# Trunk of gated feed-forward, S5 state-space and MoBA attention phases

A Trainium2 kernel in Tile, and a series of changes to it. Each change is traced through the code, then its result is given.

The kernel runs a list of phases over 256 rows of width 1024. `Stream` loads weights on `nc.sync` into three `raw` buffers and splits each half into `hi` and `lo` parts on ScalarE and VectorE, and PE multiplies them as three products. While the first feed-forward phase runs, `tables` builds the S5 tables and stores them to DRAM scratch; `ld_a`, `ld_e` and `ld_b` load them back block by block. In `s5`, `t1h` multiplies two blocks in two halves on 64-row groups into PSUM tiles `S`, `rot` scans them on VectorE, `y_out` forms the outputs, and `glu` sums eight products per block into four `acc` banks that reuse the banks of `S[0]` to `S[3]`. Tile places the semaphores and hands out slots, and a small ScalarE copy into `order` stands between the two halves of `t1h`.

## The inputs

The reference program's inputs, by name, type and shape:

~~~text
x: float32 [1, 256, 1024]
ffn_norm: float32 [2, 2, 1024]
ffn_w_gate: float32 [2, 2, 1024, 2816]
ffn_w_up: float32 [2, 2, 1024, 2816]
ffn_w_down: float32 [2, 2, 2816, 1024]
mix_norm: float32 [2, 1024]
s5_w_in: float32 [1, 1024, 1024]
s5_a_re: float32 [1, 64, 64]
s5_a_im: float32 [1, 64, 64]
s5_log_dt: float32 [1, 64]
s5_b_re: float32 [1, 64, 64, 16]
s5_b_im: float32 [1, 64, 64, 16]
s5_c_re: float32 [1, 64, 16, 64]
s5_c_im: float32 [1, 64, 16, 64]
s5_d: float32 [1, 1024]
s5_w_glu: float32 [1, 1024, 1024]
s5_w_out: float32 [1, 1024, 1024]
moba_w_qkv: float32 [1, 1024, 3072]
moba_q_norm: float32 [1, 128]
moba_k_norm: float32 [1, 128]
moba_w_out: float32 [1, 1024, 1024]
~~~

## The kernel

This version passes the check below. Parts that the changes do not touch are left out, as marked.

~~~python
import math
from contextlib import ExitStack
import numpy as np
import concourse.bass as bass
import concourse.tile as tile
from concourse import mybir
from concourse._compat import with_exitstack
F32 = mybir.dt.float32
F32R = mybir.dt.float32r
AF = mybir.ActivationFunctionType
OP = mybir.AluOpType
AX = mybir.AxisListType
D = 1024
SEQ = 256
DFF = 2816
NJ = DFF // 256
HEADS = 8
EPS = 1e-6
RAW = 3
HB = 9
NEG = -3.0e38
TWO_PI = 2.0 * math.pi
MAGIC = 12582912.0
XO = {'f00': 0, 's5': 0, 'g': 48, 'f01': 56, 'f10': 48, 'moba': 0, 'f11': 48}
AO = (72, 72, 72, 72)
OO = 72
LOADS, C_AT, E_AT, B_AT, DENSE, LAG, PACE, AGE = (22, 24, 26, 28), 44, 26, 36, 0.46, 12, 4.0, 8.0
class Stream:
# ... lines 29 to 45 left out
    def dmas(self):
        while self.nd < len(self.units) and (self.nd < RAW or self.nd - RAW in self.freed):
            t = self.rp.tile([128, 2048], F32, name="raw", tag="raw", bufs=RAW)
            self.units[self.nd][1](t)
            self.raw[self.nd] = t
            self.issued[self.nd] = self.clock()
            self.nd += 1
    def free_raw(self, u):
        self.freed.add(u)
        self.dmas()
    def can(self):
        return self.ns < len(self.halves) and self.halves[self.ns][0] < self.nd and bool(self.slots)
    def split(self):
# ... lines 59 to 62 left out
        hi = self.hp.tile([128, 1024], F32R, name="whi", tag=f"whi{slot}", bufs=1)
        lo = self.hp.tile([128, 1024], F32R, name="wlo", tag=f"wlo{slot}", bufs=1)
        gains = self.units[u][2]
        if gains is None:
            n = 512 if self.ns == 0 else 1024
            for a in range(0, 1024, n):
                c = slice(a, a + n)
                nc.scalar.activation(hi[:, c], r[:, c], AF.Copy)
                nc.vector.tensor_tensor(lo[:, c], r[:, c], hi[:, c].bitcast(F32), op=OP.subtract)
        else:
            for a in range(2):
                c = slice(a * 512, a * 512 + 512)
                g = self.gT[:, gains + 2 * i + a:gains + 2 * i + a + 1]
                nc.scalar.activation(hi[:, c], r[:, c], AF.Identity, scale=g)
                nc.vector.scalar_tensor_tensor(lo[:, c], r[:, c], g, hi[:, c].bitcast(F32),
                                               op0=OP.mult, op1=OP.subtract)
        self.hl[self.ns] = (hi, lo, slot)
        self.ns += 1
        if i == 1:
            self.free_raw(u)
    def old(self, u):
        return not self.aged or self.clock() - self.issued[u] >= AGE
    def pump(self, n=1):
        while n > 0 and self.can() and self.old(self.halves[self.ns][0]):
            self.split()
            n -= 1
    def get(self, u, i):
        s = self.first[u] + i
        while self.ns <= s:
            assert self.can(), (s, self.ns, self.nd)
            self.split()
        return self.hl[s][:2]
    def release(self, u, i):
        s = self.first[u] + i
        self.slots.append(self.hl.pop(s)[2])
@with_exitstack
def trunk_kernel(ctx: ExitStack, tc, x, ffn_norm, ffn_w_gate, ffn_w_up, ffn_w_down, mix_norm,
# ... lines 100 to 104 left out
    cp = ctx.enter_context(tc.tile_pool(name="const", bufs=1))
    rp = ctx.enter_context(tc.tile_pool(name="raws", bufs=RAW))
    hp = ctx.enter_context(tc.tile_pool(name="hl", bufs=HB))
    xp = ctx.enter_context(tc.tile_pool(name="xt", bufs=1))
    sp = ctx.enter_context(tc.tile_pool(name="small", bufs=2))
    fp = ctx.enter_context(tc.tile_pool(name="ffn", bufs=2))
    pp = ctx.enter_context(tc.tile_pool(name="ps", bufs=1, space=bass.MemoryType.PSUM))
    dp = ctx.enter_context(tc.tile_pool(name="scratch", bufs=1, space=bass.MemoryType.DRAM))
    def psM():
        return pp.tile([128, 512], F32, name="pM", tag="M", bufs=2)
    def psR():
        return pp.tile([128, 512], F32, name="pR", tag="R", bufs=2)
    def psA(i):
        return pp.tile([128, 512], F32, name=f"pA{i}", tag=f"A{i}", bufs=1)
    mm = nc.tensor.matmul
    NB = 8
    EW = 2 * 4 * 65
    dA = [dp.tile([128, 1024], F32, name=f"dA_{b}") for b in range(NB)]
    dE = [dp.tile([128, 4 * EW], F32, name=f"dE_{b}") for b in range(2)]
    dB = [dp.tile([128, 1536], F32, name=f"dB_{b}") for b in range(NB)]
    units = []
    where = {}
    GAIN = {"f00": None, "f01": 8, "f10": 16, "f11": 24, "s5": 32, "moba": 40}
    def add(key, load, gains=None):
        where[key] = len(units)
        units.append((key, load, gains))
# ... lines 131 to 143 left out
    def ld_rows(w, r0):
        def f(t):
            nc.sync.dma_start(t.rearrange("p (k c) -> p k c", c=1024),
                              w[r0:r0 + 256, :].rearrange("(k p) c -> p k c", p=128))
        return f
    def ld_cols(w, r0, c0):
        def f(t):
            nc.sync.dma_start(t.rearrange("p (k c) -> p k c", c=512),
                              w[r0:r0 + 512, c0:c0 + 512].rearrange("(k p) c -> p k c", p=128))
        return f
    def ffn_units(tag, l, i):
        for j in range(NJ + 1):
            if j < NJ:
                for a in range(2):
                    add((tag, "g", j, a), ld_gu(l, i, j, a, 2 if j == 0 else 4),
                        GAIN[tag] and GAIN[tag] + 4 * a)
            if j:
                add((tag, "d", j - 1), ld_rows(ffn_w_down[l, i], (j - 1) * 256))
# ... lines 162 to 169 left out
    QKV = [("k", 0), ("q", 0), ("k", 1), ("q", 1), ("v", 0), ("v", 1)]
    QOFF = {"q": 0, "k": 1024, "v": 2048}
    def moba_units():
        for kind, hh in QKV:
            for a in range(2):
                add((kind, hh, a), ld_cols(moba_w_qkv[0], a * 512, QOFF[kind] + hh * 512), GAIN["moba"] + 4 * a)
        for b in range(4):
            add(("mo", b), ld_rows(moba_w_out[0], b * 256))
    for ph in phases:
        if ph[0] == "f":
            ffn_units(ph, int(ph[1]), int(ph[2]))
        elif ph == "s5":
            s5_units()
        else:
            moba_units()
    ones = cp.tile([128, 128], F32, name="ones")
    nc.gpsimd.memset(ones, 1.0)
    def warm(func):
        w = sp.tile([128, 1], F32, name="warm", tag="warm", bufs=1)
        nc.scalar.activation(w, ones[:, 0:1], func)
    cst = cp.tile([128, 320], F32, name="cst")
# ... lines 191 to 195 left out
    gn = cp.tile([32, 128], F32, name="gn")
    gm2 = cp.tile([16, 128], F32, name="gm2")
    h2 = cp.tile([128, 2, D], F32, name="h2")
    h = [h2[:, t, :] for t in range(2)]
    xn = [hp.tile([128, D], F32, name="xn", tag=tag, bufs=1) for tag in (f"whi{HB - 1}", f"wlo{HB - 1}")]
    def ld_x(c, n):
        for t in range(2):
            nc.sync.dma_start(xn[t][:, c:c + n], x[0, t * 128:(t + 1) * 128, c:c + n])
    def ld_h(s):
        nc.sync.dma_start(h2[s * 32:s * 32 + 32, :, :],
                          bass.AP(tensor=x.tensor, offset=x.offset + s * D,
                                  ap=[[4 * D, 32], [128 * D, 2], [1, D]]))
    def rows(t, s, n):
        return [(t * 128 + s) * D + n * 512, [[4 * D, 32], [1, 512]]]
# ... lines 210 to 213 left out
    if "s5" in phases:
        rho = cp.tile([128, 32], F32, name="rho")
        tstack, lstack, xstack = ExitStack(), ExitStack(), ExitStack()
        tabp = tstack.enter_context(tc.tile_pool(name="tab", bufs=1))
        scn = tabp.tile([32, 2, 128], F32, name="scn")
        ldt = tabp.tile([32, 2], F32, name="ldt")
        dnat = tabp.tile([32, 32], F32, name="dnat")
# ... lines 221 to 225 left out
    gT = cp.tile([128, 48], F32, name="gT")
    st.gT = gT
    def gains():
        ps = psR()
        nc.tensor.transpose(ps[:, 0:32], gn, ident[0:32, 0:32])
        nc.vector.tensor_copy(gT[:, 0:32], ps[:, 0:32])
    def more_loads():
        nc.sync.dma_start(gm2, mix_norm.rearrange("l (k p) -> (l k) p", p=128))
        nc.sync.dma_start(cst[:, 128:320], consts[:, 128:320])
    def more_gains():
        ps = psR()
        nc.tensor.transpose(ps[:, 0:16], gm2, ident[0:16, 0:16])
        nc.vector.tensor_copy(gT[:, 32:48], ps[:, 0:16])
    X = {}
    XP = [xp]
    Rr = {}
    def rsq(o, v, n):
        e = sp.tile([128, n], F32, name="rs_e", tag=f"rs_e{n}", bufs=2)
        nc.gpsimd.tensor_tensor(o, v, nhalf[:, 0:n], op=OP.pow)
        nc.gpsimd.tensor_tensor(e, o, o, op=OP.mult)
        nc.gpsimd.tensor_tensor(e, e, v, op=OP.mult)
        nc.gpsimd.tensor_scalar(e, e, -0.5, 1.5, op0=OP.mult, op1=OP.add)
        nc.gpsimd.tensor_tensor(o, o, e, op=OP.mult)
    nhalf = cp.tile([128, 8], F32, name="nhalf")
    nc.gpsimd.memset(nhalf, -0.5)
    SS = {}
    def home(pool, ph):
        xa = pool.tile([128, 4224], F32R, name="xa")
        v = xa[:, XO[ph]:XO[ph] + 4096].rearrange("p (i k c) -> p i k c", i=2, c=256)
        return v[:, 0], v[:, 1]
    def prep(t, n, ph, sq=True):
# ... lines 257 to 265 left out
        xh, xl = (X[p][:, n * 4:n * 4 + 4, t * 128:t * 128 + 128] for p in "hl")
        nc.scalar.activation(xh, pv, AF.Copy)
        nc.vector.tensor_tensor(xl, pv, xh.bitcast(F32), op=OP.subtract)
        if sq:
            squares(t, n)
    def squares(t, n):
        if n == 0:
            SS[t] = sp.tile([128, 2], F32, name="ss", tag="ss", bufs=4)
        hh = h[t][:, n * 512:(n + 1) * 512]
        sq = sp.tile([128, 512], mybir.dt.bfloat16, name="sq", tag="sq", bufs=1)
        nc.scalar.activation(sq, hh, AF.Square, accum_out=SS[t][:, n:n + 1])
        if n == 1:
            v = sp.tile([128, 1], F32, name="ms", tag="ms", bufs=4)
            nc.gpsimd.tensor_tensor(v, SS[t][:, 0:1], SS[t][:, 1:2], op=OP.add)
            nc.gpsimd.tensor_scalar(v, v, 1.0 / D, EPS, op0=OP.mult, op1=OP.add)
            r = sp.tile([128, 1], F32, name="rr", tag="rr", bufs=4)
            rsq(r, v, 1)
            Rr[t] = r
    RP = [None]
    def diag_of_r():
        for t in range(2):
            Rr["diag", t] = RP[0].tile([128, 128], F32, name="rdiag", tag="rdiag", bufs=2)
            nc.vector.tensor_scalar(Rr["diag", t], ident, Rr[t], None, op0=OP.mult)
    def rows_of_r():
        ps = psR()
        for t in range(2):
            mm(ps[:, t * 128:(t + 1) * 128], ones, Rr["diag", t], start=True, stop=True)
        Rr["row"] = RP[0].tile([128, 256], F32, name="rrow", tag="rrow", bufs=1)
        nc.vector.tensor_copy(Rr["row"], ps[:, 0:256])
    def finish(t, n, acc, scale):
        hh = h[t][:, n * 512:(n + 1) * 512]
        nc.vector.scalar_tensor_tensor(hh, acc, scale, hh, op0=OP.mult, op1=OP.add)
    def boundary(nxt, parts, acc, scale, mid=None, pumps=()):
        if nxt is not None and nxt[0] == "f":
            order = [(0, 0), (1, 0), (0, 1), (1, 1)]
        else:
            order = [(0, 0), (0, 1), (1, 0), (1, 1)]
        for i in range(2):
            for part in parts[:-1]:
                part(*order[i])
            if mid is not None and i == 0:
                mid()
        for i, (t, n) in enumerate(order):
            for part in parts[-1:] if i < 2 else parts:
                part(t, n)
            finish(t, n, acc[2 * t + n], scale)
            if nxt is None:
                store(t, n)
            elif i:
                prep(*order[i - 1], nxt)
            if i in pumps:
                st.pump()
    def entry_hooks(ph):
        return {2: [lambda: prep(1, 1, ph)]}
    def mm3(o, xh, xl, wh, wl, start, stop):
        mm(o, xh, wh, start=start, stop=False)
        mm(o, xh, wl, start=False, stop=False)
        mm(o, xl, wh, start=False, stop=stop)
# ... lines 324 to 348 left out
    def store(t, n):
        hh = h[t][:, n * 512:(n + 1) * 512]
        for s in range(4):
            off, ap = rows(t, s, n)
            (nc.sync, nc.scalar)[s % 2].dma_start(bass.AP(tensor=out.tensor, offset=out.offset + off, ap=ap),
                                                  hh[s * 32:s * 32 + 32])
    def ffn(tag, nxt, hooks, fill, to_rows, to_columns):
        V = nc.vector
        acc = [None] * 4
        AT, AC = {}, {}
# ... lines 359 to 392 left out
        def gated(j, t, ps, pumps=1):
            sg = fp.tile([128, 512], F32, name="sg", tag="gr", bufs=2)[:, 0:256]
            nc.scalar.activation(sg, ps[:, 0:256], AF.Silu, scale=Rr[t])
            if (j, t) != (L, 1):
                st.pump(pumps)
            AC[t] = fp.tile([128, 256], F32, name="act", bufs=2)
            V.scalar_tensor_tensor(AC[t], ps[:, 256:512], Rr[t], sg, op0=OP.mult, op1=OP.mult)
        def tr(j, t):
            if t == 0:
                AT[j] = []
                for i, n in enumerate(("ah", "al")):
                    o = AO[2 * i + j % 2]
                    a2 = fp.tile([128, 640], F32R, name=n, bufs=2)
# ... lines 406 to 411 left out
            ah, al = (x[:, :, t * 128:t * 128 + 128] for x in AT[j])
            nc.scalar.activation(ah, pv, AF.Copy)
            V.tensor_tensor(al, pv, ah.bitcast(F32), op=OP.subtract)
        def dn(j, f):
            u = where[tag, "d", j]
# ... lines 417 to 425 left out
        L = NJ - 1
        for j in range(NJ):
# ... lines 428 to 430 left out
            gu(j, 0, {1: [to_rows], 3: [to_columns], 4: [lambda: gated(0, 0, p0[0], 0)], 5: [lambda: gated(0, 1, p0[1], 0)],
                      7: [lambda: tr(0, 0)]} if j == 1 else {6: [lambda: tr(j - 1, 1)]})
            if j > 1:
                dn(j - 2, 1)
            gu(j, 1, {1: [lambda: tr(0, 1)] if j == 1 else [], 6: [lambda: tr(j, 0)]})
            if j:
                dn(j - 1, 0)
        def part(j, f):
            return lambda t, n: bank_mm(acc, t, n, *AT[j], where[tag, "d", j], [f], False, (j, f) == (L, 1))
# ... lines 440 to 443 left out
    def ffn_w(tag, nxt, entry):
        V = nc.vector
        acc = [None] * 4
        AT = {}
# ... lines 448 to 468 left out
        def act(j, f, ps):
            gr = fp.tile([128, 2, 256], F32, name="gr", bufs=2)
            V.tensor_tensor(gr, ps.rearrange("p (i c) -> p i c", i=2),
                            Rr["row"][:, None, :].to_broadcast([128, 2, 256]), op=OP.mult)
            sg = fp.tile([128, 256], F32, name="sg", bufs=1)
# ... lines 474 to 476 left out
            a = fp.tile([128, 256], F32, name="act", bufs=2)
            V.tensor_tensor(a, gr[:, 1, :], sg, op=OP.mult)
            if f == 0:
                AT[j] = []
                for i, n in enumerate(("ah", "al")):
                    o = AO[2 * i + j % 2]
                    a2 = fp.tile([128, 640], F32R, name=n, bufs=2)
                    AT[j].append(a2[:, o:o + 512].rearrange("p (f c) -> p f c", c=256))
            ah, al = (x[:, f, :] for x in AT[j])
            nc.scalar.activation(ah, a, AF.Copy)
            V.tensor_tensor(al, a, ah.bitcast(F32), op=OP.subtract)
        def dn(j, f):
            u = where[tag, "d", j]
            for t in range(2):
                for n in range(2):
                    if j == 0 and f == 0:
                        acc[2 * t + n] = psA(2 * t + n)
                    bank_mm(acc, t, n, *AT[j], u, [f], j == 0 and f == 0, False, 2 if t + n == 2 else 1)
                if t == 1:
                    st.release(u, f)
                st.pump()
        L = NJ - 1
# ... lines 499 to 513 left out
        def part(j, f):
            return lambda t, n: bank_mm(acc, t, n, *AT[j], where[tag, "d", j], [f], False, (j, f) == (L, 1))
# ... lines 516 to 519 left out
    def tables(tp):
        V, P = nc.vector, nc.gpsimd
        def T(name, *shape):
            return tp.tile([128] + list(shape), F32, name=name)
        def tt(o, a, b, op, eng=V):
            eng.tensor_tensor(o, a, b, op=op)
        def ts(o, a, s1, s2, op0, op1, eng=V):
            if op1 is None:
                eng.tensor_scalar(o, a, s1, None, op0=op0)
            else:
                eng.tensor_scalar(o, a, s1, s2, op0=op0, op1=op1)
        MPs = [T(f"mp{k}", 2, 4, 4, 2, 16) for k in range(2)]
        TT = T("tt", 2, 4, 4, 2, 16)
# ... lines 533 to 539 left out
        bn = [tp.tile([128, 32, 16], F32, name="bn", tag="n0", bufs=2) for i in range(2)]
        cn = tp.tile([128, 1280], F32, name="cn", tag="n1", bufs=2)[:, 0:1024].rearrange("p (i a c) -> p i a c", i=2, c=64)
        def ld_b4(i, c):
            b = (s5_b_re, s5_b_im)[i]
            nc.sync.dma_start(bn[i][:, 8 * c:8 * c + 8], bass.AP(tensor=b.tensor, offset=b.offset + 16384 * c,
                                                                 ap=[[16, 128], [2048, 8], [1, 16]]))
        def ld_c2(i, a):
            c = (s5_c_re, s5_c_im)[i]
            nc.sync.dma_start(cn[:, i, 4 * a:4 * a + 4], bass.AP(tensor=c.tensor, offset=c.offset + 32768 * a,
                                                                 ap=[[64, 128], [8192, 4], [1, 64]]))
# ... lines 550 to 552 left out
        dtb = tp.tile([32, 2, 64], F32, name="dtb")
# ... lines 554 to 561 left out
        gm = tp.tile([32, 2], F32, name="gm")
        i2 = ident[0:32, 0:32].rearrange("p (g n) -> p g n", g=2)
        V.reduce_sum(gm, i2, axis=AX.X)
        i16 = tp.tile([32, 16], F32, name="i16")
# ... lines 566 to 577 left out
        def pt(o, a, b, op):
            P.tensor_tensor(o, a, b, op=op)
        def pts(o, a, s1, op0, s2=None, op1=None):
            if op1 is None:
                P.tensor_scalar(o, a, s1, None, op0=op0)
            else:
                P.tensor_scalar(o, a, s1, s2, op0=op0, op1=op1)
        z0, z1 = T("z0", 1024), T("z1", 1024)
        E = T("e", 2, 16, 65)
        def e_init(hf):
            qs = slice(16 * hf, 16 * hf + 16)
            V.memset(E[:, 0, :, 0:1], 1.0)
            V.memset(E[:, 1, :, 0:1], 0.0)
            V.tensor_copy(E[:, 0, :, 1:2], c4[:, qs, None])
            V.tensor_copy(E[:, 1, :, 1:2], s4[:, qs, None])
        def e_step(m, q0=0, nq=16, part=None):
# ... lines 594 to 600 left out
            if part != 0:
                tt(o[:, 0], u[:, 0], v[:, 1], OP.subtract)
                tt(o[:, 1], u[:, 1], v[:, 0], OP.add)
        def e_store(hf):
            nc.gpsimd.dma_start(dE[hf], E.rearrange("p i q c -> p (i q c)"))
# ... lines 606 to 612 left out
        pts(q, aim, 1.0 / TWO_PI, OP.mult, MAGIC, OP.add)
        pts(q, q, MAGIC, OP.subtract)
        c1 = 6.28125
        c2 = float(np.floor((TWO_PI - c1) * 2 ** 20) / 2 ** 20)
        c3 = TWO_PI - c1 - c2
        for k, c in enumerate((c1, c2, c3)):
            pts(e0, q, c, OP.mult)
            pt(y, y if k else aim, e0, OP.subtract)
        pts(y, y, 0.5, OP.mult)
        pt(y2, y, y, OP.mult)
        for k, n in enumerate(range(15, 1, -2)):
            if k:
                pt(sc, sc, cf7[:, k, :, None].to_broadcast([128, 2, 32]), OP.add)
                pt(sc, sc, y2[:, None, :].to_broadcast([128, 2, 32]), OP.mult)
            else:
                pt(sc, y2[:, None, :].to_broadcast([128, 2, 32]), cf7[:, k, :, None].to_broadcast([128, 2, 32]), OP.mult)
        pts(sc, sc, 1.0, OP.add)
        pt(sn, sn, y, OP.mult)
        rden = T("rden", 32)
        def dbl(s_o, c_o, s_i, c_i):
            pt(e0, s_i, c_i, OP.mult)
            pt(e1, s_i, s_i, OP.mult)
            pts(s_o, e0, 2.0, OP.mult)
            pts(c_o, e1, -2.0, OP.mult, 1.0, OP.add)
# ... lines 637 to 646 left out
        def cm(o, x, y):
            pt(u2, lt[:, :, :, x], lt[:, None, 0, :, y].to_broadcast([128, 2, 32]), OP.mult)
            pt(w2, lt[:, :, :, x], lt[:, None, 1, :, y].to_broadcast([128, 2, 32]), OP.mult)
            pt(lt[:, 0, :, o], u2[:, 0], w2[:, 1], OP.subtract)
            pt(lt[:, 1, :, o], u2[:, 1], w2[:, 0], OP.add)
        cfr, cfi = T("cfr", 32), T("cfi", 32)
# ... lines 653 to 661 left out
        pt(e1, y, ai, OP.mult)
        pt(e0, e0, e1, OP.subtract)
        pt(cfi, e0, rden, OP.mult)
        ncf = T("ncf", 32)
        pts(ncf, cfr, -1.0, OP.mult)
        CF = ((cfr, ncf), (cfi, cfi))
# ... lines 668 to 670 left out
        L = [T(f"l{i}", 8, 2, 2, 4, 4) for i in range(2)]
        for i, a in enumerate((ltr, lti)):
            av = a.rearrange("p (b q) s -> p b q s", b=8)
            for k in range(2):
                P.tensor_copy(L[i][:, :, 0, k], av)
                for s in range(3):
                    o = L[i][:, :, 1, k, :, s]
                    if i == 0:
                        P.tensor_copy(o, av[:, :, :, 2 - s])
                    else:
                        pts(o, av[:, :, :, 2 - s], -1.0, OP.mult)
                P.memset(L[i][:, :, 1, k, :, 3], 1.0 - i)
        cb = T("cb", 8, 2, 2, 4, 16)
        def b_all(k):
            if k < 2:
                for i in range(2):
                    tt((z0, z1)[k][:, 512 * i:512 * i + 512].rearrange("p (q n) -> p q n", n=16), bn[i],
                       CF[k][i][:, :, None].to_broadcast([128, 32, 16]), OP.mult)
            else:
                u, v = (z.rearrange("p (i b x) -> p i b x", b=8, i=2) for z in (z0, z1))
                o = cb.rearrange("p b m i q n -> p b m i (q n)")[:, :, 1]
                tt(o[:, :, 0], u[:, 0], v[:, 1], OP.subtract)
                tt(o[:, :, 1], u[:, 1], v[:, 0], OP.subtract)
        def c_tr(i, a):
            ps = psR()
            for b in range(4):
                nc.tensor.transpose(ps[0:64, b * 128:(b + 1) * 128], cn[:, i, 4 * a + b, :], ident)
            pv = ps[0:64].rearrange("p (b q g n) -> p b q g n", b=4, g=2, n=16)
            for g in range(2):
                nc.scalar.activation(cb[g * 64:(g + 1) * 64, 4 * a:4 * a + 4, 0, i], pv[:, :, :, g, :], AF.Copy)
        HALF = [slice(0, 64), slice(64, 128)]
        ZC = {}
        def muls(b, k):
            tt((z0, z1)[k].rearrange("p (x s n) -> p x s n", s=4, n=16),
               cb[:, b].rearrange("p m i q n -> p (m i q) n")[:, :, None, :].to_broadcast([128, 16, 4, 16]),
               L[k][:, b].rearrange("p m i q s -> p (m i q) s")[:, :, :, None].to_broadcast([128, 16, 4, 16]), OP.mult)
        def sums(b, i):
            if i == 0:
                ZC[b] = tp.tile([128, 2, 2, 4, 80], F32, name="zc", tag="n1", bufs=2)
# ... lines 710 to 712 left out
            x, y = ((u[:, :, 0], v[:, :, 1]), (u[:, :, 1], v[:, :, 0]))[i]
            tt(ZC[b][:, :, i, :, 16:80], x, y, (OP.subtract, OP.add)[i])
        def spread(b):
            d_diag(b)
            tv, mv = (o.rearrange("p i q s g n -> p (i q) s g n") for o in (TT, MPs[b % 2]))
            zv = ZC[b].rearrange("p m i q (s n) -> p m (i q) s n", n=16)
            for g, r in enumerate(HALF):
                nc.scalar.activation(tv[r, :, :, g, :], zv[r, 0, :, 1:5], AF.Copy)
                nc.scalar.activation(mv[r, :, :, g, :], zv[r, 1, :, 1:5], AF.Copy)
            for i in range(2):
                nc.gpsimd.dma_start(dB[b][:, 512 * i:512 * i + 512].rearrange("p (q x) -> p q x", q=4),
                                    TT[:, i].rearrange("p q t g n -> p q (t g n)"))
        def t1_tab(b, i):
            t1 = tp.tile([128, 4, 128], F32, name="t1", tag="n0", bufs=2)
            ps = psR()
            for q4 in range(4):
                nc.tensor.transpose(ps[:, q4 * 128:(q4 + 1) * 128],
                                    MPs[b % 2][:, i, q4].rearrange("p s g n -> p (s g n)"), ident)
            nc.scalar.activation(t1.rearrange("p q c -> p (q c)"), ps, AF.Copy)
            nc.gpsimd.dma_start(dA[b][:, i * 512:(i + 1) * 512], t1.rearrange("p q c -> p (q c)"))
        DG = {}
        def d_diag(b):
            DG[b] = tp.tile([32, 4, 16], F32, name="dg", bufs=2)
            P.tensor_tensor(DG[b], i16[:, None, :].to_broadcast([32, 4, 16]),
                            dTq[0:32, 4 * b:4 * b + 4, None].to_broadcast([32, 4, 16]), op=OP.mult)
# ... lines 738 to 763 left out
        def add_spread(b):
            work.append((0.0, B_AT, (spread, b), [(t3_tab, b), (t1_tab, b, 0), (t1_tab, b, 1)], 3 * (b - 1)))
        add_e(0)
        for k, w in enumerate((1.2, 1.2, 1.4)):
            work.append((w, B_AT, (b_all, k), (), -4))
        for b in range(NB):
            for w, f in ((1.2, (muls, b, 0)), (None, b - 1), (1.2, (muls, b, 1)), (0.7, (sums, b, 0)), (0.7, (sums, b, 1))):
                if w is not None:
                    work.append((w, B_AT, f, (), 0))
                elif b:
                    add_spread(b - 1)
        add_e(1, NB - 1)
        later = [(C_AT + 1.4 * k, c_tr) + divmod(k, 2) for k in range(4)]
        done = [-4]
# ... lines 778 to 788 left out
            while work and work[0][1] <= now and credit >= work[0][0] and done[0] >= work[0][4]:
                w, _, f, pe, _ = work.pop(0)
                f[0](*f[1:])
                credit -= w
                t = max([now + LAG] + [a[0] + PACE for a in later])
                later += [(t + PACE * k,) + a for k, a in enumerate(pe)]
            yield
        tstack.close()
        LP.append(lstack.enter_context(tc.tile_pool(name="load", bufs=3)))
        for b in range(4):
            ld_a(b)
            if b < 3:
                ld_e(b)
        for b in range(3):
            ld_b(b)
    LP, TA, TE, TB = [], {}, {}, {}
    def ld_a(b):
        TA[b] = LP[0].tile([128, 1024], F32, name="TA", bufs=4)
        nc.sync.dma_start(TA[b], dA[b])
    def ld_e(b):
        TE[b] = LP[0].tile([128, 2, 4, 65], F32, name="TE", bufs=3)
        nc.sync.dma_start(TE[b], dE[b // 4].rearrange("p (i q c) -> p i q c", i=2, c=65)[:, :, (b % 4) * 4:(b % 4) * 4 + 4])
    def ld_b(b):
        TB[b] = LP[0].tile([128, 1536], F32, name="TB", bufs=3)
        nc.sync.dma_start(TB[b], dB[b])
    def s5(nxt, entry):
        V, P = nc.vector, nc.gpsimd
        wstack = ExitStack()
        wp = wstack.enter_context(tc.tile_pool(name="s5", bufs=1))
        S, H = {}, {}
        GT, YG = {}, {}
        acc = [None] * 4
        U = wp.tile([128, 32, 2, 32], F32, name="U")
        gf = [fp.tile([128, 640], F32, name="gf", tag=("ah", "al")[i // 2], bufs=2)[:, 0:512]
              .rearrange("p (f c) -> p f c", c=256) for i in range(4)]
        def w_in(c0, w, t, hooks, pumps=(1, 5)):
# ... lines 825 to 835 left out
                    if t == 1 and cc + w == 512:
                        st.release(us[k // 4], (k % 4) // 2)
                    if k in pumps:
                        st.pump()
            un = wp.tile([128, 512], F32, name="un", bufs=1)[:, 0:w]
            nc.scalar.activation(un, ps[:, 0:w], AF.Identity, scale=Rr[t])
            V.transpose(U[:, c0 // 32:(c0 + w) // 32, t, :], un.rearrange("p (q c) -> p q c", c=32))
        def t1h(b0, half):
            bs = (b0, b0 + 1)
            if half == 0:
                for b in bs:
                    S[b] = psA(b) if b < 4 else psM()
            tv = [TA[b].rearrange("p (i q c) -> p i q c", i=2, c=128) for b in bs]
            for i in range(2):
                for q in range(4):
                    c = i * 256 + q * 64
                    for j in range(4):
                        x, g = (j + half) % 2, (j + j // 2) % 2
                        r = half ^ x
                        mm(S[bs[x]][g * 64:g * 64 + 64, c:c + 64], tv[x][r * 64:r * 64 + 64, i, q, g * 64:g * 64 + 64],
                           U[r * 64:r * 64 + 64, 4 * bs[x] + q, :, :], start=half + i + q == 0, stop=half == 1,
                           skip_group_check=True)
            if half == 0:
                order = wp.tile([64, 8], F32, name="order", bufs=2)
                nc.scalar.activation(order, S[bs[1]][0:64].rearrange("p (x c) -> p x c", c=64)[:, :, 0], AF.Copy)
            else:
                for b in bs:
                    del TA[b]
                for b in bs:
                    if b + 4 < NB:
                        ld_a(b + 4)
        def rot(b):
            sv = S.pop(b).rearrange("p (i q c) -> p i q c", i=2, c=64)
            e = TE.pop(b)
            ec, es = (e[:, None, i] for i in range(2))
            rh = wp.tile([128, 4, 65], F32, name="rh", bufs=1)
            V.memset(rh[:, :, 0:1], 0.0)
            nc.scalar.activation(rh[:, :, 1:65], rho[:, 4 * b:4 * b + 4, None].to_broadcast([128, 4, 64]), AF.Copy)
            wv = [fp.tile([128, 2, 4, 64], F32, name=f"wv{i}", tag="gr", bufs=2) for i in range(2)]
            pv = [wp.tile([128, 2, 4, 64], F32, name=f"pv{i}", bufs=1) for i in range(2)]
            zi = wp.tile([128, 2, 4, 65], F32, name="zi", bufs=1)
            zo = wp.tile([128, 2, 4, 65], F32, name="zo", bufs=2)
            hr = wp.tile([128, 2, 4, 64], F32, name="hr", bufs=2)
            def bc(a, lo):
                return a[:, :, :, lo:lo + 64].to_broadcast([128, 2, 4, 64])
            V.memset(zi[:, :, :, 0:1], 0.0)
            V.tensor_tensor(wv[0], sv, bc(ec, 1), op=OP.mult)
            V.tensor_tensor(wv[1], sv, bc(es, 1), op=OP.mult)
            V.scalar_tensor_tensor(zi[:, 0, :, 1:65], wv[0][:, 0], 1.0, wv[1][:, 1], op0=OP.mult, op1=OP.subtract)
            V.scalar_tensor_tensor(zi[:, 1, :, 1:65], wv[0][:, 1], 1.0, wv[1][:, 0], op0=OP.mult, op1=OP.add)
            for i in range(2):
                V.tensor_tensor_scan(zo[:, i].rearrange("p q c -> p (q c)"),
                                     rh.rearrange("p q c -> p (q c)"),
                                     zi[:, i].rearrange("p q c -> p (q c)"), 0.0, op0=OP.mult, op1=OP.add)
            z = zo[:, :, :, 0:64]
            P.tensor_tensor(pv[0], z, bc(ec, 0), op=OP.mult)
            P.tensor_tensor(pv[1], z, bc(es, 0), op=OP.mult)
            P.tensor_tensor(hr[:, 0], pv[0][:, 0], pv[1][:, 1], op=OP.add)
            P.tensor_tensor(hr[:, 1], pv[0][:, 1], pv[1][:, 0], op=OP.subtract)
            H[b] = hr
        def rot_ld(b):
            rot(b)
            if 0 < b < NB - 2:
                ld_e(b + 2)
        def y_out(b):
            tb = TB.pop(b)
            v2 = tb[:, 0:1024].rearrange("p (i q c) -> p i q c", i=2, c=128)
            v3 = tb[:, 1024:1536].rearrange("p (q c) -> p q c", c=128)
            ps = psR()
            hr = H.pop(b)
            for t in range(2):
                for x in range(3):
                    for q in range(4):
                        u, v = ((U[:, 4 * b + q, t, :], v3[:, q, :]) if x == 0 else
                                (hr[:, x - 1, q, t * 32:t * 32 + 32], v2[:, x - 1, q, :]))
                        mm(ps[q * 32:q * 32 + 32, t * 128:t * 128 + 128], u, v, start=x == 0, stop=x == 2,
                           skip_group_check=True)
            if b + 3 < NB:
                ld_b(b + 3)
            yg = fp.tile([128, 256], F32, name="yg", tag="act", bufs=2)
            nc.scalar.activation(yg, ps[:, 0:256], AF.Gelu_apprx_tanh)
            YG[b] = yg
        def g_parts(b):
            yg = YG.pop(b)
            if b == 0:
                GT["h"], GT["l"] = home(xp, "g")
            g = gf[b // 2][:, b % 2, :]
            V.transpose(g, yg)
            nc.scalar.activation(GT["h"][:, b, :], g, AF.Copy)
            V.scalar_tensor_tensor(GT["l"][:, b, :], g, 1.0, GT["h"][:, b, :].bitcast(F32),
                                   op0=OP.mult, op1=OP.subtract)
        def glu(b, os=range(8)):
            u = where["glu", b // 2]
            if (b, os[0]) == (0, 0):
                for i in range(4):
                    acc[i] = psA(i)
            gh, gl = GT["h"][:, b, :], GT["l"][:, b, :]
            wh, wl = st.get(u, b % 2)
            for o in os:
                d = acc[o // 2][:, (o % 2) * 256:(o % 2) * 256 + 256]
                c = slice(o * 128, o * 128 + 128)
                mm(d, wh[:, c], gh, start=b == 0 and o % 2 == 0, stop=False, skip_group_check=True)
                mm(d, wh[:, c], gl, start=False, stop=False, skip_group_check=True)
                mm(d, wl[:, c], gh, start=False, stop=b == NB - 1, skip_group_check=True)
                if o == 7:
                    st.release(u, b % 2)
                if (b, o) in GP:
                    st.pump()
        def gate(i):
            sg = fp.tile([128, 2, 256], F32, name="sg", tag="gr", bufs=2)
            nc.scalar.activation(sg, acc[i].rearrange("p (a c) -> p a c", a=2), AF.Sigmoid)
# ... lines 947 to 949 left out
            V.tensor_copy(gh, g)
            V.tensor_tensor(gl, g, gh.bitcast(F32), op=OP.subtract)
        def so(b, t, n, last=False):
            u = where["so", b]
            if b == 0:
                acc[2 * t + n] = psA(2 * t + n)
            gh, gl = (GT[p][:, 2 * b:2 * b + 2, :] for p in "hl")
            bank_mm(acc, t, n, gh, gl, u, [0, 1], b == 0, last)
        GP = {(b, o) for b in range(6) for o in (3,)}
        w_in(0, 256, 0, entry_hooks("s5") if entry else {}, ())
        w_in(0, 256, 1, {}, ())
        w_in(256, 256, 0, {5: [lambda: t1h(0, 0)], 7: [lambda: t1h(0, 1)]}, ())
        w_in(256, 256, 1, {1: [lambda: rot_ld(0)]}, (5,))
        w_in(512, 512, 0, {4: [lambda: t1h(2, 0)], 5: [lambda: t1h(2, 1), lambda: rot_ld(1)]}, (3, 7))
        w_in(512, 512, 1, {1: [lambda: rot_ld(2)], 4: [lambda: y_out(0)], 6: [lambda: g_parts(0)]}, (3,))
        rot_ld(3)
        y_out(1)
        g_parts(1)
# ... lines 968 to 970 left out
        t1h(4, 1)
        rot_ld(4)
        y_out(2)
        g_parts(2)
        glu(1)
        rot_ld(5)
        y_out(3)
        g_parts(3)
# ... lines 979 to 981 left out
        t1h(6, 1)
        rot_ld(6)
        y_out(4)
        g_parts(4)
        glu(3)
        rot_ld(7)
        y_out(5)
        g_parts(5)
# ... lines 990 to 997 left out
        XP[0] = xstack.enter_context(tc.tile_pool(name="xt2", bufs=1))
# ... lines 999 to 1017 left out
    def moba(nxt):
        V, P = nc.vector, nc.gpsimd
        SCL = 128 ** -0.5
        with tc.tile_pool(name="moba", bufs=1) as wp:
            gq = wp.tile([128, 2, 128], F32, name="gq")
# ... lines 1023 to 1025 left out
            vs = [wp.tile([128, D], F32, name=f"vs{t}") for t in range(2)]
            oa = wp.tile([128, 4224], F32R, name="oa")
# ... lines 1028 to 1030 left out
            def chunk(kind, hh, t, hooks):
# ... lines 1032 to 1037 left out
                qs = fp.tile([128, 512], F32, name="qs", tag="gr", bufs=2)
                nc.scalar.activation(qs, ps, AF.Identity, scale=Rr[t])
                ss = wp.tile([128, 4], F32, name="qss", bufs=2)
                sq = wp.tile([128, 128], F32, name="qsq", bufs=1)
# ... lines 1042 to 1044 left out
                rs = wp.tile([128, 4], F32, name="qrs", bufs=2)
                rsq(rs, ss, 4)
                QS[kind, hh, t] = (qs, rs)
            def rope(kind, hh, t):
                qs, rs = QS.pop((kind, hh, t))
                qn = wp.tile([128, 4, 128], F32, name="qn", bufs=2)
                g = gq[:, 0 if kind == "q" else 1, :]
                for i in range(4):
                    V.scalar_tensor_tensor(qn[:, i, :], qs[:, i * 128:(i + 1) * 128], rs[:, i:i + 1], g,
# ... lines 1054 to 1057 left out
                m = [wp.tile([128, 4, 16], F32, name=f"rp{i}", bufs=1) for i in range(4)]
# ... lines 1059 to 1061 left out
                V.tensor_tensor(m[3], x1, sb, op=OP.mult)
                V.tensor_tensor(x1, m[0], m[1], op=OP.subtract)
                V.tensor_tensor(x2, m[2], m[3], op=OP.add)
                QN[kind, hh, t] = qn
            def qk_tr(kind, hh, t):
                if t == 0:
                    qkT[kind, hh] = wp.tile([128, 4, 256], F32, name=kind + "T", bufs=2)
# ... lines 1069 to 1071 left out
                for i in range(4):
                    nc.tensor.transpose(pv[:, i, :], qn[:, i, :], ident)
                nc.scalar.activation(qkT[kind, hh][:, :, t * 128:(t + 1) * 128], pv, AF.Copy)
            def scores(hd):
                hh, i = divmod(hd, 4)
# ... lines 1077 to 1082 left out
                mx = wp.tile([128, 2], F32, name="mx", bufs=3)
# ... lines 1084 to 1087 left out
            def expo(hd):
                ps, mx = SC.pop(hd)
                pr = wp.tile([128, 384], F32, name="pr", bufs=4)
                sm = wp.tile([128, 2], F32, name="sm", bufs=4)
# ... lines 1092 to 1096 left out
            def normal(hd):
                pr, sm = PR[hd]
                V.reciprocal(sm, sm)
                V.tensor_scalar(pr[:, 0:128], pr[:, 0:128], sm[:, 0:1], None, op0=OP.mult)
                V.tensor_scalar(pr[:, 128:384], pr[:, 128:384], sm[:, 1:2], None, op0=OP.mult)
            def p_tr(hd):
# ... lines 1103 to 1106 left out
                PT[hd] = wp.tile([128, 384], F32, name="pT", bufs=7)
                nc.scalar.activation(PT[hd], ps[:, 0:384], AF.Copy)
            def p_v(hd):
                p = PT.pop(hd)
# ... lines 1111 to 1113 left out
                mm(ps[:, 128:256], vs[1][:, c], p[:, 256:384], start=False, stop=True)
                nc.scalar.activation(oh[:, hd, :], ps[:, 0:256], AF.Copy)
                V.tensor_tensor(ol[:, hd, :], ps[:, 0:256], oh[:, hd, :].bitcast(F32), op=OP.subtract)
            plan = {}
            def at(slot, fn, *a):
                plan.setdefault(divmod(slot, 4), []).append(lambda: fn(*a))
            prods = [(kind, hh, t) for kind, hh in QKV for t in range(2)]
            for i in range(8):
                at(4 * (i + 1) + 2, rope, *prods[i])
                at(4 * (i + 2) + (2 if i < 7 else 1), qk_tr, *prods[i])
            for hd in range(8):
                g = 24 + 4 * hd if hd < 4 else 30 + 2 * hd
                for i, fn in ((0, scores), (1, expo), (3, normal), (6, p_tr)):
                    at(g + i, fn, hd)
# ... lines 1128 to 1135 left out
            def mo(b, t, n, last=False):
                u = where["mo", b]
                if b == 0:
                    acc[2 * t + n] = psA(2 * t + n)
                bank_mm(acc, t, n, oh[:, 2 * b:2 * b + 2, :], ol[:, 2 * b:2 * b + 2, :], u, [0, 1], b == 0, last)
# ... lines 1141 to 1156 left out
    pre = []
    tab = tables(tabp) if "s5" in phases else iter(())
    next(tab, None)
    slot = [0]
    extra = [(30.0, more_loads), (50.0, more_gains)] + [(54.0 + 6 * s, lambda s=s: ld_h(s)) for s in range(4)]
    def clock():
        return slot[0]
# ... lines 1164 to 1166 left out
    def fill(dt):
        slot[0] += dt
        if slot[0] > 9.0:
            next(tab, None)
        while extra and slot[0] > extra[0][0]:
            extra.pop(0)[1]()
    def quarter(q, mid=lambda: None):
# ... lines 1174 to 1184 left out
        for k in range(2):
            g = gT[:, 2 * q + k:2 * q + k + 1]
            xh, xl = (X[p][:, 2 * q + k, :] for p in "hl")
            nc.scalar.activation(xh, pv[k], AF.Identity, scale=g)
            nc.vector.scalar_tensor_tensor(xl, pv[k], g, xh.bitcast(F32), op0=OP.mult, op1=OP.subtract)
    def busy(n):
        ps = psR()
        for _ in range(n):
            mm(ps[:, 0:128], ones, ones, start=True, stop=True)
    ss4 = sp.tile([128, 2, 2], F32, name="ss4", tag="ss4", bufs=1)
    v2, rn, r2 = (sp.tile([128, 2], F32, name=n, tag=n, bufs=1) for n in ("ms2", "rn2", "rr2"))
    rT = []
    def square(t, n):
        sq = sp.tile([128, 512], mybir.dt.bfloat16, name="sq", tag="sq", bufs=1)
        nc.scalar.activation(sq, xn[t][:, n * 512:(n + 1) * 512], AF.Square, accum_out=ss4[:, t, n:n + 1])
    def factors():
        nc.gpsimd.tensor_tensor(v2, ss4[:, :, 0], ss4[:, :, 1], op=OP.add)
        nc.gpsimd.tensor_scalar(v2, v2, 1.0 / D, EPS, op0=OP.mult, op1=OP.add)
        rsq(rn, v2, 2)
        st.slots.append(HB - 1)
    def to_rows():
        ps = psR()
        nc.tensor.transpose(ps[0:2, 0:128], rn, ident)
        rT.append(sp.tile([128, 256], F32, name="rT", tag="sq", bufs=1)[0:2, 0:128])
        nc.vector.tensor_copy(rT[0].rearrange("p (s i) -> p s i", s=4), ps[0:2, 0:128].rearrange("p (i s) -> p s i", s=4))
    def to_columns():
        ps = psR()
        nc.tensor.transpose(ps[:, 0:2], rT[0], ident[0:2, 0:2])
        nc.vector.tensor_copy(r2, ps[:, 0:2])
        for t in range(2):
            Rr[t] = r2[:, t:t + 1]
# ... lines 1216 to 1229 left out
    for i, ph in enumerate(phases):
        nxt = phases[i + 1] if i + 1 < len(phases) else None
        if ph[0] == "f":
            if i:
                with tc.tile_pool(name="rows", bufs=1) as RP[0]:
                    ffn_w(ph, nxt, entry_hooks(ph))
            else:
                ffn(ph, nxt, first, fill, to_rows, to_columns)
            if i and phases[i - 1] == "s5":
                xstack.close()
        else:
            if ph == "s5":
                st.aged = False
                for _ in tab:
                    slot[0] += 2.0
                s5(nxt, i > 0)
            else:
                moba(nxt)
def host_consts():
# ... lines 1249 to 1259 left out
_INS = ['x', 'ffn_norm', 'ffn_w_gate', 'ffn_w_up', 'ffn_w_down', 'mix_norm', 's5_w_in', 's5_a_re',
        's5_a_im', 's5_log_dt', 's5_b_re', 's5_b_im', 's5_c_re', 's5_c_im', 's5_d', 's5_w_glu',
        's5_w_out', 'moba_w_qkv', 'moba_q_norm', 'moba_k_norm', 'moba_w_out']
_OUTS = [((1, 256, 1024), 'float32')]
def kernel(**inputs):
# ... lines 1265 to 1270 left out
    for name in _INS + ["consts"]:
        a = np.ascontiguousarray(inputs[name])
        arrays[f"in_{name}_dram"] = a
        args.append(nc.dram_tensor(f"in_{name}_dram", a.shape, mybir.dt.from_np(a.dtype), kind="ExternalInput").ap())
    for i, (shape, dtype) in enumerate(_OUTS):
        dt = mybir.dt.from_np(np.dtype(dtype))
        args.append(nc.dram_tensor(f"out_{i}_dram", shape, dt, kind="ExternalOutput").ap())
# ... lines 1278 to 1283 left out
~~~

## The check

Each version is built for the chip and then run in the instruction-level simulator with its race detector on. The run must end, and the outputs must be finite and agree with the reference within bounds. A version can fail by a data race (a PSUM bank conflict among them), a semaphore race, a deadlock, NaN or inf, wrong values, a read of memory that it has not written, or a refusal by the build. The simulator fills memory that was never written with NaN and refuses most reads of bytes that still belong to an earlier tile. Tile gives a tile its slot at its first write; tiles of one tag take their slots in the order in which the code first writes them, while other ready work may be reordered; a deadlock over slots is found when the kernel is built.

## Change 1, to the kernel above

~~~diff
--- before.py
+++ after.py
@@ -803,7 +803,7 @@
             ld_b(b)
     LP, TA, TE, TB = [], {}, {}, {}
     def ld_a(b):
-        TA[b] = LP[0].tile([128, 1024], F32, name="TA", bufs=4)
+        TA[b] = LP[0].tile([128, 1024], F32, name="TA", bufs=3)
         nc.sync.dma_start(TA[b], dA[b])
     def ld_e(b):
         TE[b] = LP[0].tile([128, 2, 4, 65], F32, name="TE", bufs=3)
~~~

The change lowers the buffer count of the `TA` tiles that `ld_a` allocates from four to three. Two things are to be checked: whether `ld_a(3)`, issued with the first loads, can get its slot without depending on work that waits behind it, and whether each `ld_a(b + 4)` issued in `t1h` overwrites a `TA` slot only after the last matmul that reads it.

`ld_a(3)` is the fourth `TA` tile, so with three slots it waits for `TA[0]` or `TA[1]`, both last read in `t1h(0, 1)`. Those matmuls read `TA[0]`, `TA[1]` and `U`, none of which `ld_a(3)` or the `ld_b` loads behind it bring, so these loads do not keep its slot from coming free. Blocks 3 and 4 take the slots freed by `t1h(0, 1)`, blocks 5 and 6 those of `t1h(2, 1)`; each overwrites a tile already read.

`ld_a(7)` then finds blocks 4, 5 and 6 holding the slots. Blocks 4 and 5 are read until `t1h(4, 1)`. On PE that call follows block 0 of `glu`, because the code writes block 0 before it and the kernel's `tc.manual_schedule()` keeps PE in the written order.

Block 0 needs `psA(3)`, one buffer, held by `S[3]` until `rot(3)` reads it. `rot(3)` pops `TE[3]`, and `rot_ld(1)` issues `ld_e(3)` after `t1h(2, 1)`, behind `ld_a(7)` on `nc.sync`. The Trainium skill ("DMA: Bandwidth & Descriptors") puts a DMA's wait on the issuing sequencer, so `ld_e(3)` waits too. The circle is closed.

Verdict: it deadlocks.

Result: the version deadlocked.

~~~text
DeadlockException: Deadlock detected!
Tile TA_2736 (needed by I-2737, InstDMACopy from kernel.py::807) is waiting for a slot of tag 'TA' (without tag= or offset=, a tile's tag is its name) of pool 'load' (bufs=3); all of that tag's slots are held by TA_2571, TA_2573, TA_2734.
Tile pA3_2933 (needed by I-2992, InstMatmult from kernel.py::937) is waiting for a slot of tag 'A3' of pool 'ps' (bufs=1); all of that tag's slots are held by pA3_2664.
If the tiles on a line above must be live at the same time, raise bufs= for their tag or give some of them another tag.
  line 1278, in kernel: with tile.TileContext(nc) as tc:
~~~

## Change 2, to the kernel above

~~~diff
--- before.py
+++ after.py
@@ -926,7 +926,7 @@
                                    op0=OP.mult, op1=OP.subtract)
         def glu(b, os=range(8)):
             u = where["glu", b // 2]
-            if (b, os[0]) == (0, 0):
+            if b == 0:
                 for i in range(4):
                     acc[i] = psA(i)
             gh, gl = GT["h"][:, b, :], GT["l"][:, b, :]
~~~

The change makes `glu` allocate the four `acc` tiles on every call with `b == 0`, whatever `os` starts with. Two things are to be checked: whether the `acc` tiles that `gate` reads hold every product issued by all calls of `glu` for block 0, and whether each `psA(i)` tile receives its bank only after the last use of the tile before it.

The parameter `os` selects some of a block's eight products, and the version it starts from tests `os[0]` to tell the call of block 0 that starts at product 0 from one that starts later. The first of these writes product 0 into columns 0–255 of `acc[0]`. The later call now runs `acc[i] = psA(i)` again. `acc[0]` then names a new tile, and this call, starting past 0, puts no product 0 into it.

`psA(0)` has `bufs=1`. The new tile gets the bank only after the old tile's last matmul, so the hand-over is ordered and the second place holds.

`glu(1)` runs the default `range(8)`. At `o` = 0 its `start=b == 0 and o % 2 == 0` is False, so it adds onto columns 0–255 of the new `acc[0]`. Those bytes still belong to the earlier tile, and the simulator refuses the read. On a chip the single buffer is the same bank, so the add would meet the partial sums unharmed; the rule broken is the simulator's.

Verdict: it reads memory that it has not written, or goes out of bounds.

Result: the version read memory that it had not written, or went out of bounds.

~~~text
RuntimeError: Attempt to read data for psum tensor pA0_2976 (id: 113) accessed memory that's potentially conflicting with
  - pA0_2930 (line 118, id: 110)
~~~

## Change 3, to the kernel above

~~~diff
--- before.py
+++ after.py
@@ -855,10 +855,7 @@
                         mm(S[bs[x]][g * 64:g * 64 + 64, c:c + 64], tv[x][r * 64:r * 64 + 64, i, q, g * 64:g * 64 + 64],
                            U[r * 64:r * 64 + 64, 4 * bs[x] + q, :, :], start=half + i + q == 0, stop=half == 1,
                            skip_group_check=True)
-            if half == 0:
-                order = wp.tile([64, 8], F32, name="order", bufs=2)
-                nc.scalar.activation(order, S[bs[1]][0:64].rearrange("p (x c) -> p x c", c=64)[:, :, 0], AF.Copy)
-            else:
+            if half == 1:
                 for b in bs:
                     del TA[b]
                 for b in bs:
~~~

The change removes the `order` tile and the ScalarE copy from `S[bs[1]]` into it, leaving `t1h` with no step after its first half. Two things are to be checked: whether first-half matmuls finish writing a bank and quadrant of `S` before second-half matmuls from the other row group write there, and whether `TA` entries are still deleted and reloaded only after their last read.

In the first half `j` = 3 gives `x` = 1, `g` = 0, `r` = 1. At `i` = 1 and `q` = 3 this is the half's last matmul, and it writes columns 448–511 of `S[bs[1]][0:64]` from partitions 64–127. In the second half `j` = 0 gives `x` = 1, `g` = 0, `r` = 0: its first matmul writes columns 0–63 of the same `S[bs[1]][0:64]` from partitions 0–63.

The removed copy read `S[bs[1]][0:64]` in all eight column groups. It waited for that last matmul, and the first matmul of the second half waited for the copy. Now both are PE instructions with no wait between them, and the Trainium skill ("PSUM — Partial Sum Buffer") says software must order row tiles that share a bank and quadrant.

Under `if half == 1:` the `TA` entries are still deleted and `ld_a(b + 4)` called after the last matmul, and Tile reuses a slot only after its tile's last read. That place holds; the bank of `psA(1)` in `t1h(0, 1)` does not, and its two writes race.

Verdict: it fails with a data race.

Result: the version failed with a data race.

~~~text
PsumBankConflict: PSUM bank conflict (core 0): PE WRITE(pA1_2498) and the earlier PE WRITE(pA1_2498) both use PSUM bank 2, partitions 0-31, and nothing orders them: the earlier instruction is PE instruction #1144 and engine PE is only synchronized with PE instructions through #1097. PSUM collision: two Tensor Engine matmuls from different row tiles (stationary operands at SBUF partitions 64 and 0, tiling mode 64x64) write the same PSUM bank quadrant (partitions 0-63 and 0-63) without ordering. The PE array runs different row tiles of one tiling mode concurrently; on trn2 this is NRT error 1004 (PSUM_COLLISION) at 4 or more fp32 columns per matmul and silently wrong sums at 1-2 columns. Order the two with a semaphore wait, or put them on different banks. (neuron-cc's scheduler fences such pairs, in a pass concourse does not run; Tile serializes the accesses to each PSUM bank.)
[cut]
~~~
